# A change to a kernel

A Trainium2 kernel in Tile for eight cores. Each change is traced through the code before it is run; then its result is given, and at the end why.

## The inputs

From the reference program:

~~~python
D_MODEL = 2048
BATCH = 1
SEQ = 256
DEPTH = 2
CHUNK = 64
Q_BLOCK = 128
EPS = 1e-6
M_HEADS = 4
M_DQK = 128
M_DV = 256
F_HEADS = 8
F_DH = 128
G_HEADS = 4
G_DK = 256
G_DV = 512
G_RANK = 16
G_TAU = 16.0
D_FF = 5632
CONV_W = 3
N_EVEN = (DEPTH + 1) // 2
N_ODD = DEPTH // 2
EVEN_SIZES = (M_HEADS * M_DQK, M_HEADS * M_DQK, M_HEADS * M_DV, M_HEADS * M_DV, 2 * M_HEADS,
              F_HEADS * F_DH, F_HEADS * F_DH, F_HEADS * F_DH, F_HEADS)
EVEN_IN = sum(EVEN_SIZES)
EVEN_OUT = M_HEADS * M_DV + F_HEADS * F_DH
ODD_SIZES = (G_HEADS * G_DK, G_HEADS * G_DK, G_HEADS * G_DV, G_HEADS * G_DV, G_RANK)
ODD_IN = sum(ODD_SIZES)
ODD_OUT = G_HEADS * G_DV
kernel_name = "hybrid_mlstm_fox_gla_convffn_block"
~~~

The reference program's inputs, by name, type and shape, before any split over the cores:

~~~text
x: bfloat16 [1, 256, 2048]
c: bfloat16 [1, 2048]
ada_w: bfloat16 [2, 2048, 12288]
ada_b: bfloat16 [2, 12288]
norm_w: bfloat16 [2, 4, 2048]
even_in_w: bfloat16 [1, 2048, 6160]
m_gate_b: bfloat16 [1, 8]
m_norm_w: bfloat16 [1, 1024]
fox_f_b: bfloat16 [1, 8]
even_out_w: bfloat16 [1, 2048, 2048]
odd_in_w: bfloat16 [1, 2048, 6160]
gla_a_w2: bfloat16 [1, 16, 1024]
gla_a_b: bfloat16 [1, 1024]
gla_norm_w: bfloat16 [1, 2048]
odd_out_w: bfloat16 [1, 2048, 2048]
ffn_in_w: bfloat16 [2, 2048, 11264]
ffn_conv_w: bfloat16 [2, 3, 1, 11264]
ffn_conv_b: bfloat16 [2, 11264]
ffn_out_w: bfloat16 [2, 5632, 2048]
~~~

## The kernel

This version passes the check below. Parts that the changes do not touch are left out, as marked.

~~~python
from contextlib import ExitStack
import concourse.bass as bass
from concourse import mybir
BF = mybir.dt.bfloat16
F32 = mybir.dt.float32
I32 = mybir.dt.int32
AF = mybir.ActivationFunctionType
ALU = mybir.AluOpType
AX = mybir.AxisListType
ET = mybir.EngineType
GROUPS = [list(range(8))]
EPS = 1e-6
P = 128
TB = 128
NT = 16
# ... lines 16 to 18 left out
BIG = 1.0e30
MMT = 1.06
def input_shard_spec():
    return {}
class Order:
    def __init__(self):
# ... lines 25 to 32 stand in the diff
        while self.gens:
            g = min(self.gens, key=lambda s: (max(s[1], self.free[s[3]]), s[2], s[1]))
            self.now = max(g[1], self.free[g[3]])
# ... lines 36 to 40 left out
            cost, lat, prio = step[:3]
            if cost and g[3]:
                self.free[g[3]] = self.now + cost
            g[1] = self.now + cost + lat
            g[2] = prio
# ... lines 46 to 50 left out
def build(tc, nc, ins, outs):
    pid = nc.partition_id()
    q4 = pid % 4
    role = pid // 4
    hd = pid // 2
    od = Order()
    ready = set()
    st = ExitStack()
    with st:
        cst = st.enter_context(tc.sbuf_pool(name="cst", bufs=1))
        ring_w = st.enter_context(tc.sbuf_pool(name="ring_w", bufs=RING_W))
        ring_v = st.enter_context(tc.sbuf_pool(name="ring_v", bufs=RING_V))
        act = st.enter_context(tc.sbuf_pool(name="act", bufs=2))
        wk = st.enter_context(tc.sbuf_pool(name="wk", bufs=2))
        ps_mm = st.enter_context(tc.psum_pool(name="psmm", bufs=2))
        ps_yo = st.enter_context(tc.psum_pool(name="psyo", bufs=2))
        ps_at = st.enter_context(tc.psum_pool(name="psat", bufs=2))
        ps_st = st.enter_context(tc.psum_pool(name="psst", bufs=1))
        ps_ad = st.enter_context(tc.psum_pool(name="psad", bufs=1))
        V, S, T, G = nc.vector, nc.scalar, nc.tensor, nc.gpsimd
# ... lines 71 to 79 left out
        def load(dst, src, us):
            np = 4 if us > 2.0 else 2 if us > 1.3 else 1
            n = dst.shape[1] // np
            for p in range(np):
                sl = slice(p * n, (p + 1) * n)
# ... lines 85 to 105 left out
        def wait_for(*chunks):
            t = max(c[1] for c in chunks)
            return max(0.0, t - od.now)
# ... lines 109 to 139 left out
        def load_rest():
            nonlocal w_ea, w_eb, w_ec, w_v, w_eo, w_a0b, w_fi, w_a0c, w_fo, w_a1a, w_a1b, w_ga, w_oq, w_ok, w_ov, w_or, w_oo
            w_ea = [chunk([P, 8, 256], cols(ew, q4 * 256 + role * 1032 + 2048, 256, r), "wea") for r in half_rows]
            w_eb = chunk([P, 16, P], cols(ew, q4 * 128 * (role + 1) + role * 4104, P), "web", 2.9)
# ... lines 144 to 168 left out
            w_oq = ocols(hd * 256)
            w_ok = ocols(hd * 256 + 1024)
            w_ov = ocols(pid * 256 + 2048)
            w_or = ocols(pid * 256 + 4096)
            w_oo = [chunk([P, 2048], ins["odd_out_w"][0, bass.ds(pid * 256 + s * P, P), :], "woo") for s in range(2)]
# ... lines 174 to 180 left out
        one_f = cst.tile([P, P], F32, name="one_f")
        V.memset(one_f[:], 1.0)
        ident_f = cst.tile([P, P], F32, name="ident_f")
        upper = cst.tile([P, P], F32, name="upper")
# ... lines 185 to 188 left out
        maskd = cst.tile([P, P], F32, name="maskd")
        tri(maskd[:], zero_f[:], False, NEG)
# ... lines 191 to 193 left out
        V.tensor_scalar(nupper[:], upper[:], -1.0, None, ALU.mult)
# ... lines 195 to 201 left out
        for hf in range(2):
            nc.gpsimd.dma_start(out=xo[hf][:], in_=ins["x"][0, bass.ds(pid * NT + hf * TB, NT), :])
        mgb = cst.tile([P, 8], BF, name="mgb")
        nc.gpsimd.dma_start(out=mgb[:], in_=ins["m_gate_b"][0:1, :].to_broadcast([P, 8]))
        ffb = cst.tile([P, 8], BF, name="ffb")
        nc.gpsimd.dma_start(out=ffb[:], in_=ins["fox_f_b"][0:1, :].to_broadcast([P, 8]))
        srow = cst.tile([6, P], BF, name="srow")
        nc.gpsimd.dma_start(out=srow[0:2, :], in_=ins["m_norm_w"][0, bass.ds(q4 * 256, 256)].rearrange("(s p) -> s p", p=P))
        nc.gpsimd.dma_start(out=srow[2:4, :], in_=ins["gla_norm_w"][0, bass.ds(pid * 256, 256)].rearrange("(s p) -> s p", p=P))
        nc.gpsimd.dma_start(out=srow[4:6, :], in_=ins["gla_a_b"][0, bass.ds(hd * 256, 256)].rearrange("(s p) -> s p", p=P))
# ... lines 212 to 225 left out
        ml, fx, nml, nhml, floor, fxq, mlq = [rl[:, i:i + 1] for i in range(7)]
        V.tensor_copy(ml, rtab[:, bass.ds(pid, 1)])
        V.tensor_scalar(fx, ml, -1.0, 1.0, ALU.mult, ALU.add)
        V.tensor_scalar(nml, ml, -1.0, None, ALU.mult)
        V.tensor_scalar(nhml, ml, -0.5, None, ALU.mult)
        V.tensor_scalar(floor, fx, NEG, None, ALU.mult)
        V.tensor_scalar(fxq, fx, QS, None, ALU.mult)
        V.tensor_scalar(mlq, ml, QS, None, ALU.mult)
# ... lines 234 to 239 stand in the diff
                n = cc.remote_dma_broadcast_einops(dst, src, remote_sem=recv, repeat=pattern)
                cc.wait_inc(recv, n, acquire=[dst])
        def alltoall(dst, src, stream):
            with tc.collective(replica_groups=GROUPS, shared_outs=[dst], sems=1, stream=stream) as cc:
                (recv,) = cc.sems
# ... lines 245 to 259 stand in the diff
            t = wk.tile([P, n], F32, tag="rs_t", name="rs_t")
            for _ in range(2):
                V.scalar_tensor_tensor(t[:], y[:], -0.5, y[:], ALU.mult, ALU.mult)
# ... lines 263 to 265 left out
                V.scalar_tensor_tensor(y[:], t[:], 1.5, y[:], ALU.add, ALU.mult)
# ... lines 267 to 269 left out
        S.activation(e[:], crow[:], AF.Exp, scale=-1.0)
        V.tensor_scalar(e[:], e[:], BIG, None, ALU.min)
        S.activation(e[:], e[:], AF.Ln, bias=1.0)
        S.activation(e[:], e[:], AF.Exp, scale=-1.0)
# ... lines 274 to 278 left out
        def prep_x(hf):
# ... lines 280 to 283 left out
            S.activation(r[:], ss[:], AF.Ln, bias=epsc[:], scale=1.0 / 2048)
            S.activation(r[:], r[:], AF.Exp, scale=-0.5)
# ... lines 286 to 290 left out
        def prep_x2(hf):
            xn = xns[hf]
            xt = act.tile([P, 16, TB], BF, tag="A", name="xt")
            for g in range(2):
                pt = ptile([P, 8, TB], BF)
                for j in range(8):
                    T.transpose(pt[:, j, :], xn[:, (8 * g + j) * P:(8 * g + j + 1) * P], ident[:])
                if g == 0:
                    V.tensor_copy(xt[:, 8 * g:8 * g + 8, :], pt[:])
                else:
                    S.copy(xt[:, 8 * g:8 * g + 8, :], pt[:])
            xh[hf] = xt
        def prep_own(hf):
            m = cst.tile([P, 16, NT], F32, name="xm%d" % hf)
            pt = ptile([P, 16, NT], BF)
# ... lines 306 to 309 left out
        def gemv(parts, ntile, name):
            pa = ps_ad.tile([P, 16], F32, tag="ad", name="pad_" + name)
# ... lines 312 to 347 left out
        M = {}
        prm = cst.tile([P, 6], F32, name="prm")
        weff = cst.tile([P, 2], F32, name="weff")
        gbias = cst.tile([P, 2], F32, name="gbias")
# ... lines 352 to 367 left out
        def params_b():
            pt = ptile([P, 6], BF)
            T.transpose(pt[:], srow[:], ident[0:6, 0:6])
            V.tensor_copy(prm[:], pt[:])
            V.tensor_scalar(weff[:], prm[:, 0:2], -1.0, ml, ALU.add, ALU.mult)
            V.tensor_scalar(weff[:], weff[:], 1.0, None, ALU.add)
# ... lines 374 to 390 left out
        BULK = "bulk"
# ... lines 392 to 397 left out
        def outproj(ws, ys, hf, mid=None):
            src = act.tile([P, 8, 16, NT], BF, tag="A", name="a2as")
            pos = []
            def group(g):
                po = ptile([P, 4, TB], F32, ps_yo, "yo")
                for jj in range(4):
                    f = 4 * g + jj
                    for i, (w, y) in enumerate(zip(ws, ys)):
                        T.matmul(po[:, jj, :], lhsT=w[0][:, f * P:(f + 1) * P], rhs=y, start=(i == 0), stop=(i == len(ws) - 1))
                pos.append(po[:].rearrange("p j (s t) -> p s j t", t=NT))
                return 4 * len(ws) * 0.067
            def drain(g, rr):
# ... lines 410 to 412 left out
                else:
                    V.tensor_tensor(dst, pos[g], rr[:].rearrange("p (s t) -> p s t", t=NT).unsqueeze(2).to_broadcast([P, 8, 4, NT]), ALU.mult)
            rr = None
            if mid:
                yield group(0), 0, 0
                yield group(1), 0, 0
                rr = yield from mid
# ... lines 420 to 432 left out
            yield 0, 4.2 + (0.7 if mid else 0.0) + (1.0 if od.now < 150 else 0.0), 0
            return rcv
        def bc_t(col):
            return col.unsqueeze(2).to_broadcast([P, 16, NT])
        def bc_j(row):
            return row.unsqueeze(1).to_broadcast([P, 16, NT])
        def sumsq(sq):
            pss = ptile([P, NT], F32, ps_st, "st")
            for j in range(16):
                T.matmul(pss[:], lhsT=m2048[:], rhs=sq[:, j, :], start=(j == 0), stop=(j == 15))
            return pss
# ... lines 444 to 449 stand in the diff
            y = py[:].rearrange("p (j t) -> p j t", t=NT)
            sq = wk.tile([P, 16, NT], BF, name="sq")
            S.activation(sq[:], y, AF.Square)
            yg = wk.tile([P, 16, NT], F32, tag="M", name="yg")
# ... lines 454 to 459 stand in the diff
            yield 0.34, 0.13, 0, "dve"
            if last:
                fb = wk.tile([P, 16, NT], BF, tag="sq", name="fb")
                V.tensor_tensor(fb[:], xm[hf][:], yg[:], ALU.add)
                yield 0.34, 0.2, 0
                return fb
            V.tensor_tensor(xm[hf][:], xm[hf][:], yg[:], ALU.add)
            yield 0.34, 0.13, 0, "dve"
        def renorm(hf, a, sh, fast):
            while a not in M:
                yield 0, 0.3, 0
            sq = wk.tile([P, 16, NT], BF, name="sq")
            S.activation(sq[:], xm[hf][:], AF.Square)
# ... lines 473 to 478 stand in the diff
            yield 0.34, 0.13, 0, "dve"
            hs = act.tile([P, 16, NT], BF, name="hs")
            V.tensor_tensor(hs[:], xa[:], bc_t(M[sh]), ALU.add)
            hr = act.tile([P, 8, 16, NT], BF, tag="B", name="hr")
            allgather(hr[:].rearrange("p r j t -> p r (j t)"), hs[:].rearrange("p j t -> p (j t)"), "R p f -> S p R f", "h%d" % hf)
            yield 0.34, 4.0, BULK
            return hr
        def rhs_g(t):
            return [t[:, :, j, :] for j in range(16)]
        kT = cst.tile([P, 2, 256], BF, name="kT")
        vtok = cst.tile([P, 2, 256], BF, name="vtok")
        bm = [cst.tile([P, 2, TB], F32, name="bmA"), cst.tile([P, 2, 256], F32, name="bmB")]
        lf = cst.tile([P, 2, 2], F32, name="lf")
# ... lines 492 to 608 stand in the diff
            rr = wk.tile([P, TB], F32, name="rr")
            S.activation(rr[:], pn[:], AF.Ln, bias=epsc[:])
            S.activation(rr[:], rr[:], AF.Exp, scale=nhml)
# ... lines 612 to 618 left out
        for i in range(2):
            V.memset(ats[i][:], 0.0)
        abg = prm[:, 4:6]
# ... lines 622 to 705 stand in the diff
                             start=(t == 0), stop=(t == 1), tile_position=(0, 64 * u))
# ... lines 707 to 731 stand in the diff
                    for t in range(2):
                        T.matmul(po[:, s, :], lhsT=Sb[:, t, s * P:(s + 1) * P], rhs=x3[:, t, :], start=False, stop=(t == 1))
# ... lines 734 to 747 stand in the diff
            sn = wk.tile([1, TB], F32, tag="tmp", name="ssn")
            V.tensor_copy(sn[:], pn[:])
# ... lines 750 to 756 stand in the diff
                S.activation(rr[:], pq[:], AF.Ln, bias=epsc[:])
# ... lines 758 to 764 stand in the diff
        mTs = [cst.tile([P, 6, TB], BF, name="mT%d" % i) for i in range(2)]
        for i in range(2):
            V.memset(mTs[i][64:128, 5, :], 0.0)
        def activate(l, hf, c, pu, done):
            t0 = hf * TB
            mT = mTs[hf]
            D = "dve"
            def u(k, i):
# ... lines 773 to 778 stand in the diff
                g = wk.tile([P, TB], F32, tag="cvg", name="cvg")
                S.activation(g[:], pu[:, 1, :], AF.Identity, scale=w(kg, 2), bias=w(kg, 3))
                a = wk.tile([P, TB], F32, tag="cva", name="cva")
                S.activation(a[:], pu[:, 0, :], AF.Identity, scale=w(ka, 2), bias=w(ka, 3))
                yield 0, 1.1, 0.9, D
                V.scalar_tensor_tensor(g[:], u(kg, 1), w(kg, 1), g[:], ALU.mult, ALU.add)
                yield 0.26, 0, 0.9, D
                V.scalar_tensor_tensor(a[:], u(ka, 1), w(ka, 1), a[:], ALU.mult, ALU.add)
                yield 0.26, 0, 0.9, D
                V.scalar_tensor_tensor(g[:], u(kg, 0), w(kg, 0), g[:], ALU.mult, ALU.add)
                ge = wk.tile([P, TB], BF, name="ge")
                S.activation(ge[:], g[:], AF.Gelu_apprx_tanh)
                yield 0.26, 0, 0.9, D
                av = wk.tile([P, TB], BF, name="av")
                V.scalar_tensor_tensor(av[:], u(ka, 0), w(ka, 0), a[:], ALU.mult, ALU.add)
                yield 0.26, 0.5, 0.9, D
                V.tensor_tensor(mT[:, c, :], av[:], ge[:], ALU.mult)
                yield 0.14, 0, 0.9, D
            else:
                S.copy(uu[:, 10, t0 + 2:t0 + 2 + TB], pu[:, 0, :])
                a = wk.tile([P, TB], F32, tag="cva", name="cva")
                S.activation(a[:], pu[:, 0, :], AF.Identity, scale=w(10, 2), bias=w(10, 3))
                yield 0, 0.8, 0.9, D
                V.scalar_tensor_tensor(a[:], u(10, 1), w(10, 1), a[:], ALU.mult, ALU.add)
                yield 0.26, 0.13, 0.9, D
                V.scalar_tensor_tensor(a[:], u(10, 0), w(10, 0), a[:], ALU.mult, ALU.add)
# ... lines 805 to 808 left out
                yield 0.26, 0.6, 0.9, D
                V.tensor_tensor(mT[0:64, 5, :], a[0:64, :], ge[0:64, :], ALU.mult)
                yield 0.2, 0, 0.9, D
            done.add(c)
        def ffn(l, hf, hr):
            rhs = rhs_g(hr)
            wi = w_fi[l]
            done = set()
            if hf == 0:
                S.preload_act_table_set("gelu_apprx_tanh_and_others")
            for c in range(6):
                g = c // 3
# ... lines 821 to 827 stand in the diff
                        if part == 0:
                            yield MMT, 0, BULK
                else:
                    for j in range(16):
                        for part in range(2):
                            o = 64 * part
                            T.matmul(mmv(pu[o:o + 64, 0, :], rhs[j]), lhsT=wi[1][j // 8][part][0][:, j % 8, 256:320], rhs=rhs[j],
                                     start=(j == 0), stop=(j == 15), tile_position=(0, o))
                od.add(activate(l, hf, c, pu, done), od.now + MMT + 0.1, 0.9, None)
                yield MMT, 0, BULK
            while len(done) < 6:
                yield 0, 0.2, 0.8
            w = wait_for(*w_fo[l])
            yield 0, max(0.3, w), 0.8
# ... lines 842 to 847 stand in the diff
                    T.transpose(pt[:, j, :], fb[:, 8 * g + j, :], ident[:])
                evac(fs[:, 1024 * g:1024 * g + 1024], pt[:].rearrange("p a b -> p (a b)"))
            fo = act.tile([P, 2048], BF, tag="C", name="fo")
# ... lines 851 to 854 left out
        def half(hf):
            stage[0] = "E%d" % hf
            h = act.tile([P, 16, TB], BF, tag="B", name="h0")
            for j in range(16):
                if j % 3 != 2:
                    V.tensor_scalar(h[:, j, :], xh[hf][:, j, :], M["a_m0"][:, j:j + 1], M["sh_m0"][:, j:j + 1], ALU.mult, ALU.add)
                else:
                    S.activation(h[:, j, :], xh[hf][:, j, :], AF.Identity, bias=M["sh_m0"][:, j:j + 1], scale=M["a_m0"][:, j:j + 1])
            yield 0, 3.0, 1.0
            def named(gen, name):
                while True:
# ... lines 866 to 870 left out
                    if v[2] is BULK:
# ... lines 872 to 874 left out
            y, mid = yield from named(even(hf, h_wrap(h)), "E%d" % hf)
            ready.add("E%d" % hf)
            rc = yield from named(outproj(w_eo, [y[:, 0, :], y[:, 1, :]], hf, mid), "E%d" % hf)
            yield from named(residual(rc, hf, "gw_m0", hf == 0), "E%d" % hf)
            hr = yield from named(renorm(hf, "a_f0", "sh_f0", hf == 0), "E%d" % hf)
            while hf == 1 and "F00" not in ready:
                yield 0, 0.3, 1.0
            ys = yield from named(ffn(0, hf, hr), "F0%d" % hf)
            ready.add("F0%d" % hf)
            rc = yield from named(outproj(w_fo[0], ys, hf), "F0%d" % hf)
            if hf == 1:
                load_tail(1)
            yield from named(residual(rc, hf, "gw_f0", hf == 1), "F0%d" % hf)
            hr = yield from named(renorm(hf, "a_m1", "sh_m1", hf == 1), "F0%d" % hf)
            while hf == 1 and "state" not in ready:
                yield 0, 0.3, 1.0
            y, mid = yield from named(odd(hf, hr), "O%d" % hf)
            rc = yield from named(outproj(w_oo, [y[:, 0, :], y[:, 1, :]], hf, mid), "O%d" % hf)
            yield from named(residual(rc, hf, "gw_m1", hf == 0), "O%d" % hf)
            hr = yield from named(renorm(hf, "a_f1", "sh_f1", hf == 0), "O%d" % hf)
            while hf == 1 and "F10" not in ready:
                yield 0, 0.3, 1.0
            ys = yield from named(ffn(1, hf, hr), "F1%d" % hf)
            ready.add("F1%d" % hf)
            rc = yield from named(outproj(w_fo[1], ys, hf), "F1%d" % hf)
            fb = yield from named(residual(rc, hf, "gw_f1", hf == 1, True), "F1%d" % hf)
            yield from named(store(hf, fb), "F1%d" % hf)
# ... lines 902 to 904 left out
        def modulations():
            rcv = yield from gemv([(w_a0b, 2, 0, 6)], 6, "mod0b")
            mod = biased(rcv, 0, 2, 3, 0, 6, "mod0bm")
            M["gw_m0"] = gatew(mod[:, 0:16], 16, "gw_m0")
            M["sh_f0"] = mod[:, 16:32]
            M["a_f0"] = affine(mod[:, 32:48], 32, "a_f0")
            rcv = yield from gemv([(w_a0c, 8, 0, 2), (w_a1a, 4, 2, 4)], 6, "mod0c")
            modc = biased(rcv, 0, 5, 1, 0, 2, "mod0cm")
            M["gw_f0"] = gatew(modc[:], 48, "gw_f0")
            moda = biased(rcv, 1, 0, 2, 2, 4, "mod1am")
            M["sh_m1"] = moda[:, 0:16]
            M["a_m1"] = affine(moda[:, 16:32], 64, "a_m1")
            rcv = yield from gemv([(w_a1b, 2, 0, 8)], 8, "mod1b")
            mod = biased(rcv, 1, 2, 4, 0, 8, "mod1bm")
            M["gw_m1"] = gatew(mod[:, 0:16], 80, "gw_m1")
            M["sh_f1"] = mod[:, 16:32]
            M["a_f1"] = affine(mod[:, 32:48], 96, "a_f1")
            M["gw_f1"] = gatew(mod[:, 48:64], 112, "gw_f1")
        def startup():
# ... lines 924 to 927 left out
            while True:
# ... lines 929 to 938 left out
            mod = biased(rcv, 0, 0, 2, 0, 4, "mod0am")
            M["sh_m0"] = mod[:, 0:16]
            M["a_m0"] = affine(mod[:, 16:32], 0, "a_m0")
            od.add(half(0), od.now + 0.5, 0)
# ... lines 943 to 958 stand in the diff
        od.add(startup(), 4.0, 0)
        od.run()
~~~

## The check

Each version is built for the chip and then run in the instruction-level simulator with its race detector on. The run must end, and the outputs must be finite and agree with the reference within bounds. A version can fail by a data race, a semaphore race, a deadlock, NaN or inf, wrong values, a read of memory that it has not written, or a refusal by the build. The simulator fills memory that was never written with NaN and refuses most reads of bytes that still belong to an earlier tile. Tile gives a tile its slot at its first write; tiles of one tag take their slots in the order in which the code first writes them, while other ready work may be reordered; a deadlock over slots is found when the kernel is built.

## Change 1, to the kernel above

~~~diff
--- before.py
+++ after.py
@@ -25,8 +25,11 @@
         self.now = 0.0
         self.free = {"pe": 0.0, "dve": 0.0, None: 0.0}
         self.gens = []
+        self.held = {"at": 0, "mm": 0, "st": 0}
     def add(self, gen, ready=0.0, prio=0, eng="pe"):
         self.gens.append([gen, ready, prio, eng])
+    def room(self, tag):
+        return self.held[tag] < (1 if tag == "st" else 2)
     def use(self, eng, t):
         self.free[eng] = max(self.free[eng], self.now) + t
     def run(self):
@@ -234,6 +237,13 @@
         def ptile(shape, dt=F32, pool=None, tag="at"):
             return (pool or ps_at).tile(shape, dt, tag=tag, name="p%s_%s" % (tag, stage[0]))
         stage = ["init"]
+        def bank(tag, prio):
+            while not od.room(tag):
+                yield 0, 0.1, prio
+        def hold(tag):
+            od.held[tag] += 1
+        def release(tag):
+            od.held[tag] -= 1
         def allgather(dst, src, pattern, stream):
             with tc.collective(replica_groups=GROUPS, shared_outs=[dst], sems=1, stream=stream) as cc:
                 (recv,) = cc.sems
@@ -245,15 +255,18 @@
                 n = cc.remote_dma_broadcast_einops(dst, src, remote_sem=recv, rearrange="R p S f -> S p R f")
                 cc.wait_inc(recv, n, acquire=[dst])
         def rsqrt(src, n, fast):
+            hold("st")
             y = wk.tile([P, n], F32, tag="rs_y", name="rs_y")
             if fast:
                 S.activation(y[:], src, AF.Ln, bias=epsc[:])
                 S.activation(y[:], y[:], AF.Exp, scale=-0.5)
+                release("st")
                 yield 0.25, 0.8, 0, "dve"
                 return y
             yield 0.25, 0.15, 0, "dve"
             v = wk.tile([P, n], F32, tag="rs_v", name="rs_v")
             V.tensor_scalar(v[:], src, EPS, None, ALU.add)
+            release("st")
             yield 0.08, 0.13, 0, "dve"
             V.tensor_scalar(y[:].bitcast(I32), v[:].bitcast(I32), -0.5, float(0x5F3759DF), ALU.mult, ALU.add)
             yield 0.08, 0.13, 0, "dve"
@@ -444,6 +457,7 @@
         def residual(rcv, hf, gw, fast, last=False):
             while gw not in M:
                 yield 0, 0.3, 0
+            yield from bank("st", 0)
             py = ptile([P, 256], F32, ps_st, "st")
             for r in range(8):
                 T.matmul(py[:], lhsT=ident[:], rhs=rcv[:, r, :], start=(r == 0), stop=(r == 7))
@@ -454,6 +468,7 @@
             V.tensor_tensor(yg[:], y, bc_t(M[gw]), ALU.mult)
             od.use("dve", 0.34)
             yield 1.06, 0.8, 0
+            yield from bank("st", 0)
             pss = sumsq(sq)
             r = yield from rsqrt(pss[:], NT, fast)
             V.tensor_tensor(yg[:], yg[:], bc_j(r[:]), ALU.mult)
@@ -473,6 +488,7 @@
             xa = wk.tile([P, 16, NT], F32, tag="xa", name="xa")
             V.tensor_tensor(xa[:], xm[hf][:], bc_t(M[a]), ALU.mult)
             yield 0.34, 0.2, 0
+            yield from bank("st", 0)
             pss = sumsq(sq)
             r = yield from rsqrt(pss[:], NT, fast)
             V.tensor_tensor(xa[:], xa[:], bc_j(r[:]), ALU.mult)
@@ -492,117 +508,175 @@
         def even(hf, h):
             sl = slice(hf * TB, (hf + 1) * TB)
             ns = (hf + 1) * TB
+            D = "dve"
+            done = set()
             w = wait_for(w_g)
             if w:
                 yield 0, w, BULK
+            yield from bank("at", BULK)
             pz = ptile([P, 12])
+            hold("at")
             for j in range(16):
                 T.matmul(pz[:, 0:8], lhsT=h[:, j, :], rhs=w_g[0][:, j, :], start=(j == 0), stop=(j == 15))
-            z = wk.tile([P, 2], F32, name="z")
-            c0 = q4 * (role + 1)
-            V.tensor_tensor(z[:, 0:1], pz[:, bass.ds(c0, 1)], gbias[:, 0:1], ALU.add)
-            V.tensor_tensor(z[:, 1:2], pz[:, bass.ds(q4 * (role + 1) + 4 - role * 3, 1)], gbias[:, 1:2], ALU.add)
-            az = wk.tile([P, 2], F32, name="az")
-            S.activation(az[:], z[:], AF.Abs)
-            S.activation(az[:], az[:], AF.Exp, scale=-1.0)
-            S.activation(az[:], az[:], AF.Ln, bias=1.0)
-            ls = wk.tile([P, 2], F32, name="ls")
-            V.scalar_tensor_tensor(ls[:], z[:], 0.0, az[:], ALU.min, ALU.subtract)
-            dl = wk.tile([P, 1], F32, name="dl")
-            V.tensor_tensor(dl[:], ls[:, 0:1], ls[:, 1:2], ALU.subtract)
-            V.scalar_tensor_tensor(lf[:, hf, 0:1], dl[:], fx, ls[:, 1:2], ALU.mult, ALU.add)
-            V.tensor_copy(lf[:, hf, 1:2], ls[:, 1:2])
             ii = wk.tile([P, 1], F32, name="ii")
-            V.tensor_tensor(ii[:], z[:, 0:1], ml, ALU.mult)
+            def gates():
+                z = wk.tile([P, 2], F32, name="z")
+                c0 = q4 * (role + 1)
+                V.tensor_tensor(z[:, 0:1], pz[:, bass.ds(c0, 1)], gbias[:, 0:1], ALU.add)
+                V.tensor_tensor(z[:, 1:2], pz[:, bass.ds(q4 * (role + 1) + 4 - role * 3, 1)], gbias[:, 1:2], ALU.add)
+                release("at")
+                az = wk.tile([P, 2], F32, name="az")
+                S.activation(az[:], z[:], AF.Abs)
+                S.activation(az[:], az[:], AF.Exp, scale=-1.0)
+                S.activation(az[:], az[:], AF.Ln, bias=1.0)
+                yield 0.3, 1.0, 0.4, D
+                ls = wk.tile([P, 2], F32, name="ls")
+                V.scalar_tensor_tensor(ls[:], z[:], 0.0, az[:], ALU.min, ALU.subtract)
+                V.tensor_tensor(ii[:], z[:, 0:1], ml, ALU.mult)
+                dl = wk.tile([P, 1], F32, name="dl")
+                V.tensor_tensor(dl[:], ls[:, 0:1], ls[:, 1:2], ALU.subtract)
+                V.tensor_copy(lf[:, hf, 1:2], ls[:, 1:2])
+                V.scalar_tensor_tensor(lf[:, hf, 0:1], dl[:], fx, ls[:, 1:2], ALU.mult, ALU.add)
+                yield 0.55, 0.1, 0.4, D
+                done.add("gates")
+            od.add(gates(), od.now + 0.5 + 0.2, 0.4, D)
             yield 0.5, wait_for(*w_ea), BULK
+            yield from bank("mm", BULK)
             pa = ptile([P, 2, TB], F32, ps_mm, "mm")
+            hold("mm")
             for s in range(2):
                 project(pa[:, s, :], lambda j: w_ea[j // 8][0][:, j % 8, s * P:(s + 1) * P], h)
                 if s == 0:
-                    yield MMT + 0.5 * (1 - hf), 0, BULK
+                    yield MMT, 0, BULK
             tq = wk.tile([P, 2, TB], F32, tag="tq", name="tq")
-            V.tensor_scalar(tq[:], pa[:], fxq, None, ALU.mult)
             og = wk.tile([P, 2, TB], F32, tag="og", name="og")
-            S.activation(og[:], pa[:], AF.Exp, scale=nml)
+            def outgate():
+                V.tensor_scalar(tq[:], pa[:], fxq, None, ALU.mult)
+                S.activation(og[:], pa[:], AF.Exp, scale=nml)
+                release("mm")
+                yield 0.3, 0.6, 0.5, D
+                V.tensor_scalar(og[:], og[:], BIG, ml, ALU.min, ALU.mult)
+                S.activation(og[:], og[:], AF.Ln, bias=1.0)
+                S.activation(og[:], og[:], AF.Exp, scale=-1.0)
+                yield 0.3, 1.2, 0.5, D
+                V.tensor_tensor(og[:], og[:], weff[:].unsqueeze(2).to_broadcast([P, 2, TB]), ALU.mult)
+                yield 0.34, 0, 0.5, D
+            od.add(outgate(), od.now + MMT + 0.2, 0.4, D)
             yield MMT, 0, BULK
-            pb = ptile([P, 2, TB])
+            while "gates" not in done:
+                yield 0, 0.1, BULK
+            yield from bank("at", BULK)
+            pbf = ptile([P, 2 * TB + 2])
+            hold("at")
+            pb = pbf[:, 0:2 * TB].rearrange("p (s t) -> p s t", s=2)
+            pf = pbf[:, 2 * TB:2 * TB + 2]
             for s in range(2):
                 if hf == 1:
                     T.matmul(pb[:, s, :], lhsT=lf[:, 0, s:s + 1].to_broadcast([P, P]), rhs=none_f[:], start=True, stop=False)
                 T.matmul(pb[:, s, :], lhsT=lf[:, hf, s:s + 1].to_broadcast([P, P]), rhs=nupper[:], start=(hf == 0), stop=False)
                 T.matmul(pb[:, s, :], lhsT=ii[:].to_broadcast([P, P]), rhs=ident_f[:], start=False, stop=True)
-            pf = ptile([P, 2])
             if hf == 1:
-                T.matmul(pf[:], lhsT=one_f[:], rhs=lf[:, 0, :], start=True, stop=False)
-            T.matmul(pf[:], lhsT=upper[:], rhs=lf[:, hf, :], start=(hf == 0), stop=True)
-            V.tensor_tensor(bm[hf][:, :, ns - TB:ns], pb[:], maskd[:].unsqueeze(1).to_broadcast([P, 2, P]), ALU.add)
-            if hf == 0:
-                S.copy(bm[1][:, :, 0:TB], pb[:])
+                T.matmul(pf, lhsT=one_f[:], rhs=lf[:, 0, :], start=True, stop=False)
+            T.matmul(pf, lhsT=upper[:], rhs=lf[:, hf, :], start=(hf == 0), stop=True)
             Fc = wk.tile([P, 2], F32, name="Fc")
-            V.tensor_copy(Fc[:], pf[:])
-            yield 1.2, wait_for(w_eb), BULK
+            def bias_rows():
+                V.tensor_tensor(bm[hf][:, :, ns - TB:ns], pb, maskd[:].unsqueeze(1).to_broadcast([P, 2, P]), ALU.add)
+                if hf == 0:
+                    S.copy(bm[1][:, :, 0:TB], pb)
+                V.tensor_copy(Fc[:], pf)
+                release("at")
+                yield 0.45, 0, 0.4, D
+            od.add(bias_rows(), od.now + 1.2 + 0.5 * hf + 0.2, 0.4, D)
+            yield 1.2 + 0.5 * hf, wait_for(w_eb), BULK
+            yield from bank("mm", BULK)
             pq2 = ptile([P, 2, TB], F32, ps_mm, "mm")
+            hold("mm")
             project(pq2[:, 0, :], lambda j: w_eb[0][:, j, :], h)
             yield MMT, wait_for(w_ec), BULK
             project(pq2[:, 1, :], lambda j: w_ec[0][:, j, :], h)
             qT = wk.tile([P, 2, TB], BF, name="qT")
-            V.scalar_tensor_tensor(qT[:], pq2[:, 0:1, :].to_broadcast([P, 2, TB]), mlq, tq[:], ALU.mult, ALU.add)
-            tk = wk.tile([P, TB], F32, tag="tmp", name="tk")
-            V.tensor_scalar(tk[:], pq2[:, 0, :], fx, None, ALU.mult)
-            V.scalar_tensor_tensor(kT[:, 0, sl], pq2[:, 1, :], ml, tk[:], ALU.mult, ALU.add)
-            S.copy(kT[:, 1, sl], pq2[:, 1, :])
+            def qk():
+                V.scalar_tensor_tensor(qT[:], pq2[:, 0:1, :].to_broadcast([P, 2, TB]), mlq, tq[:], ALU.mult, ALU.add)
+                tk = wk.tile([P, TB], F32, tag="tmp", name="tk")
+                V.tensor_scalar(tk[:], pq2[:, 0, :], fx, None, ALU.mult)
+                yield 0.6, 0.13, 0.3, D
+                V.scalar_tensor_tensor(kT[:, 0, sl], pq2[:, 1, :], ml, tk[:], ALU.mult, ALU.add)
+                S.copy(kT[:, 1, sl], pq2[:, 1, :])
+                release("mm")
+                yield 0.26, 0.3, 0.3, D
+                done.add("qk")
+            od.add(qk(), od.now + MMT + 0.2, 0.3, D)
             yield MMT, wait_for(*w_v), BULK
+            yield from bank("mm", BULK)
             pv = ptile([P, 256], F32, ps_mm, "mm")
             for j in range(16):
                 T.matmul(pv[:], lhsT=h[:, j, :], rhs=w_v[j // 8][0][:, j % 8, :], start=(j == 0), stop=(j == 15))
             S.copy(vtok[:, hf, :], pv[:])
+            yield 2.1, 0, 0
+            while "qk" not in done:
+                yield 0, 0.1, 0
+            yield from bank("at", 0)
             pq = ptile([P, 2, 256])
+            hold("at")
             for s in range(2):
                 T.matmul(pq[:, s, 0:ns], lhsT=qT[:, s, :], rhs=kT[:, s, 0:ns], start=True, stop=True)
+            yield 0.25, 0.25, 0, D
             L = wk.tile([P, 2, 256], F32, tag="L", name="L")
             V.scalar_tensor_tensor(L[:, :, 0:ns], pq[:, :, 0:ns], fx, bm[hf][:], ALU.mult, ALU.add)
+            Mt = wk.tile([P, 2, 256], F32, tag="M", name="M")
+            S.activation(Mt[:, :, 0:ns], pq[:, :, 0:ns], AF.Identity, scale=ml, bias=fx)
+            release("at")
+            yield 0.4 + 0.27 * hf, 0.13, 0, D
             mx = wk.tile([P, 8], F32, name="mx")
             V.tensor_reduce(mx[:, 0:2], L[:, :, 0:ns], AX.X, ALU.max)
+            yield 0.33 + 0.27 * hf, 0.13, 0, D
             V.tensor_scalar(mx[:, 2:4], mx[:, 0:2], floor, -1.0, ALU.max, ALU.mult)
-            Mt = wk.tile([P, 2, 256], F32, tag="M", name="M")
-            S.activation(Mt[:, :, 0:ns], pq[:, :, 0:ns], AF.Identity, scale=ml, bias=fx)
             W = wk.tile([P, 2, 256], F32, tag="W", name="W")
             for s in range(2):
                 S.activation(W[:, s, 0:ns], L[:, s, 0:ns], AF.Exp, bias=mx[:, 2 + s:3 + s])
             eg = wk.tile([P, 2], F32, name="eg")
             V.tensor_tensor(eg[:], mx[:, 2:4], Fc[:], ALU.subtract)
             S.activation(eg[:], eg[:], AF.Exp, scale=ml)
-            V.tensor_scalar(og[:], og[:], BIG, ml, ALU.min, ALU.mult)
-            S.activation(og[:], og[:], AF.Ln, bias=1.0)
-            S.activation(og[:], og[:], AF.Exp, scale=-1.0)
-            yield 2.1 + 0.3, 2.0 + 0.5 * hf, 0
+            yield 0.25, 0.9 + 0.2 * hf, 0, D
             for s in range(2):
                 V.scalar_tensor_tensor(W[:, s, 0:ns], W[:, s, 0:ns], 1.0, Mt[:, s, 0:ns], ALU.mult, ALU.mult, accum_out=mx[:, 4 + s:5 + s])
             V.tensor_scalar(eg[:], eg[:], ml, None, ALU.mult)
+            yield 0.6 + 0.27 * hf, 0.1, 0, D
             V.scalar_tensor_tensor(mx[:, 6:8], mx[:, 4:6], -1.0, mx[:, 4:6], ALU.mult, ALU.max)
+            yield 0.07, 0.12, 0, D
             V.tensor_tensor(mx[:, 6:8], mx[:, 6:8], eg[:], ALU.max)
+            yield 0.07, 0.12, 0, D
             V.reciprocal(mx[:, 6:8], mx[:, 6:8])
+            yield 0.07, 0.12, 0, D
             sn = wk.tile([P, 2, 256], BF, name="sn")
             for s in range(2):
                 V.tensor_scalar(sn[:, s, 0:ns], W[:, s, 0:ns], mx[:, 6 + s:7 + s], None, ALU.mult)
-            yield 0, 1.9 + 0.3 * hf, 0
+            yield 0.26 + 0.2 * hf, 0.15, 0
+            yield from bank("at", 0)
             ptr = ptile([P, 2, 256], BF)
+            hold("at")
             for s in range(2):
                 for b in range(hf + 1):
                     T.transpose(ptr[:, s, b * TB:(b + 1) * TB], sn[:, s, b * TB:(b + 1) * TB], ident[:])
+            yield 0.2, 0.25, 0, D
             sT = wk.tile([P, 2, 256], BF, name="sT")
             V.tensor_copy(sT[:, :, 0:ns], ptr[:, :, 0:ns])
-            V.tensor_tensor(og[:], og[:], weff[:].unsqueeze(2).to_broadcast([P, 2, TB]), ALU.mult)
-            yield 0.3, 0.6, 0
+            release("at")
+            yield 0.2 + 0.13 * hf, 0.15, 0
+            yield from bank("at", 0)
             ph = ptile([P, 2, TB])
+            hold("at")
             for s in range(2):
                 for b in range(hf + 1):
                     T.matmul(ph[:, s, :], lhsT=vtok[:, b, s * P:(s + 1) * P], rhs=sT[:, s, b * TB:(b + 1) * TB], start=(b == 0), stop=(b == hf))
+            yield 0.2 + 0.13 * hf, 0.2, 0, D
             y = wk.tile([P, 2, TB], BF, name="ymix")
             V.tensor_tensor(y[:], ph[:], og[:], ALU.mult)
             sq = wk.tile([P, 2, TB], BF, name="hsq")
             S.activation(sq[:], ph[:], AF.Square)
-            yield 0.3, 0.45, 0
+            release("at")
+            yield 0.34, 0.25, 0
+            yield from bank("st", 0)
             pn = ptile([P, TB], F32, ps_st, "st")
             for s in range(2):
                 T.matmul(pn[:], lhsT=m256[:], rhs=sq[:, s, :], start=(s == 0), stop=(s == 1))
@@ -622,84 +696,138 @@
         gnw = prm[:, 2:4]
         def odd(hf, hr):
             rhs = rhs_g(hr)
+            D = "dve"
+            done = set()
             w = wait_for(w_ga)
             if w:
                 yield 0, w, BULK
+            yield from bank("at", BULK)
             pg = ptile([16, TB], F32)
             project(pg[:], lambda j: w_ga[0][:, j, :], rhs)
             ga = wk.tile([16, TB], BF, name="ga")
-            V.tensor_copy(ga[:], pg[:])
+            S.copy(ga[:], pg[:])
             hc = act.tile([P, 16, TB], BF, tag="A", name="hc")
-            V.tensor_copy(hc[:].rearrange("p j (r t) -> p r j t", t=NT), hr[:])
+            hv = hc[:].rearrange("p j (r t) -> p r j t", t=NT)
+            def copy_h():
+                for g in range(4):
+                    V.tensor_copy(hv[:, 2 * g:2 * g + 2], hr[:, 2 * g:2 * g + 2])
+                    yield 0.3, 0, 0.7, D
             yield MMT, wait_for(*w_oq), BULK
             def qkproj(wt, dst, scale):
+                yield from bank("mm", BULK)
                 pp = ptile([P, 2, TB], F32, ps_mm, "mm")
+                hold("mm")
                 for t in range(2):
                     project(pp[:, t, :], lambda j: wt[j // 8][0][:, j % 8, t * P:(t + 1) * P], rhs)
                     if t == 0:
                         yield MMT, 0, BULK
                 S.activation(dst[:], pp[:], AF.Copy, scale=scale)
-            qT = wk.tile([P, 2, TB], BF, tag="qT", name="oqT")
-            yield from qkproj(w_oq, qT, 1.0 / 16.0)
+                release("mm")
+            yield from bank("at", BULK)
             pz = ptile([P, 2, TB])
+            hold("at")
             for t in range(2):
                 T.matmul(pz[:, t, :], lhsT=aw2[:, t * P:(t + 1) * P], rhs=ga[:], start=True, stop=True)
-            z = wk.tile([P, 2, TB], F32, tag="L", name="oz")
-            V.tensor_tensor(z[:], pz[:], abg.unsqueeze(2).to_broadcast([P, 2, TB]), ALU.add)
-            az = wk.tile([P, 2, TB], F32, tag="W", name="oaz")
-            S.activation(az[:], z[:], AF.Abs)
-            S.activation(az[:], az[:], AF.Exp, scale=-1.0)
-            S.activation(az[:], az[:], AF.Ln, bias=1.0)
+            qT = wk.tile([P, 2, TB], BF, tag="qT", name="oqT")
+            k_T = wk.tile([P, 2, TB], BF, name="okT")
+            q1 = wk.tile([P, 2, TB], BF, tag="sn", name="q1")
+            k1 = wk.tile([P, 2, TB], BF, tag="sT", name="k1")
+            x2 = wk.tile([P, 2, TB], BF, name="x2")
+            x3 = wk.tile([P, 2, TB], BF, name="x3")
+            IT = 1.0 / 16.0
+            def decay():
+                z = wk.tile([P, 2, TB], F32, tag="L", name="oz")
+                V.tensor_tensor(z[:], pz[:], abg.unsqueeze(2).to_broadcast([P, 2, TB]), ALU.add)
+                release("at")
+                az = wk.tile([P, 2, TB], F32, tag="W", name="oaz")
+                S.activation(az[:], z[:], AF.Abs)
+                S.activation(az[:], az[:], AF.Exp, scale=-1.0)
+                S.activation(az[:], az[:], AF.Ln, bias=1.0)
+                yield 0.34, 1.7, 0.4, D
+                V.scalar_tensor_tensor(z[:], z[:], 0.0, az[:], ALU.min, ALU.subtract)
+                yield 0.34, 0.13, 0.4, D
+                cum = wk.tile([P, 2, TB], F32, tag="M", name="cum")
+                for t in range(2):
+                    V.tensor_tensor_scan(cum[:, t, :], one_f[:], z[:, t, :], 0.0, ALU.mult, ALU.add)
+                    yield 0.3, 0.13 * t, 0.4, D
+                d1 = wk.tile([P, 4, 64], F32, tag="tq", name="d1")
+                cv = cum[:].rearrange("p t (u i) -> p (t u) i", i=64)
+                V.tensor_tensor(d1[:], cv, cv[:, :, 31:32].to_broadcast([P, 4, 64]), ALU.subtract)
+                yield 0.34, 0.13, 0.4, D
+                V.tensor_scalar(d1[:], d1[:], 640.0, -640.0, ALU.min, ALU.max)
+                e1 = wk.tile([P, 2, TB], BF, name="e1")
+                e2 = wk.tile([P, 2, TB], BF, name="e2")
+                d1f = d1[:].rearrange("p (t u) i -> p t (u i)", t=2)
+                S.activation(e1[:], d1f, AF.Exp, scale=IT)
+                S.activation(e2[:], d1f, AF.Exp, scale=-IT)
+                yield 0.26, 0, 0.4, D
+                d2 = wk.tile([P, 2, TB], F32, tag="xa", name="d2")
+                V.tensor_tensor(d2[:], cum[:], cum[:, :, 63:64].to_broadcast([P, 2, TB]), ALU.subtract)
+                yield 0.34, 0.13, 0.4, D
+                V.scalar_tensor_tensor(d2[:], d2[:], -1.0, d2[:], ALU.mult, ALU.min)
+                e3 = wk.tile([P, 2, TB], BF, name="e3")
+                S.activation(e3[:], d2[:], AF.Exp, scale=IT)
+                e4 = wk.tile([P, 2, TB], BF, name="e4")
+                yield 0.34, 0, 0.4, D
+                if hf == 0:
+                    d3 = wk.tile([P, 2, TB], F32, tag="tq", name="d3")
+                    V.tensor_tensor(d3[:], cum[:], cum[:, :, 127:128].to_broadcast([P, 2, TB]), ALU.subtract)
+                    S.activation(e4[:], d3[:], AF.Exp, scale=-IT)
+                    yield 0.34, 0, 0.4, D
+                else:
+                    S.activation(e4[:], cum[:], AF.Exp, scale=IT)
+                while "qk" not in done:
+                    yield 0, 0.1, 0.4, D
+                V.tensor_tensor(q1[:], qT[:], e1[:], ALU.mult)
+                yield 0.2, 0, 0.4, D
+                V.tensor_tensor(k1[:], k_T[:], e2[:], ALU.mult)
+                yield 0.2, 0, 0.4, D
+                V.tensor_tensor(x2[:, :, 0:64], k_T[:, :, 0:64], e3[:, :, 0:64], ALU.mult)
+                V.tensor_tensor(x2[:, :, 64:128], qT[:, :, 64:128], e3[:, :, 64:128], ALU.mult)
+                yield 0.26, 0, 0.4, D
+                V.tensor_tensor(x3[:], k_T[:] if hf == 0 else qT[:], e4[:], ALU.mult)
+                yield 0.2, 0.1, 0.4, D
+                done.add("x")
+            od.add(decay(), od.now + 0.2 + 0.2, 0.4, D)
+            od.add(copy_h(), od.now + 2.0, 0.7, D)
+            yield from qkproj(w_oq, qT, 1.0 / 16.0)
             yield MMT + 0.2, wait_for(*w_ok), BULK
-            V.scalar_tensor_tensor(z[:], z[:], 0.0, az[:], ALU.min, ALU.subtract)
-            cum = wk.tile([P, 2, TB], F32, tag="M", name="cum")
-            for t in range(2):
-                V.tensor_tensor_scan(cum[:, t, :], one_f[:], z[:, t, :], 0.0, ALU.mult, ALU.add)
-            IT = 1.0 / 16.0
-            d1 = wk.tile([P, 4, 64], F32, tag="tq", name="d1")
-            cv = cum[:].rearrange("p t (u i) -> p (t u) i", i=64)
-            V.tensor_tensor(d1[:], cv, cv[:, :, 31:32].to_broadcast([P, 4, 64]), ALU.subtract)
-            V.tensor_scalar(d1[:], d1[:], 640.0, -640.0, ALU.min, ALU.max)
-            k_T = wk.tile([P, 2, TB], BF, name="okT")
             yield from qkproj(w_ok, k_T, 1.0)
-            e1 = wk.tile([P, 2, TB], BF, name="e1")
-            e2 = wk.tile([P, 2, TB], BF, name="e2")
-            d1f = d1[:].rearrange("p (t u) i -> p t (u i)", t=2)
-            S.activation(e1[:], d1f, AF.Exp, scale=IT)
-            S.activation(e2[:], d1f, AF.Exp, scale=-IT)
-            d2 = wk.tile([P, 2, TB], F32, tag="xa", name="d2")
-            V.tensor_tensor(d2[:], cum[:], cum[:, :, 63:64].to_broadcast([P, 2, TB]), ALU.subtract)
-            V.scalar_tensor_tensor(d2[:], d2[:], -1.0, d2[:], ALU.mult, ALU.min)
-            e3 = wk.tile([P, 2, TB], BF, name="e3")
-            S.activation(e3[:], d2[:], AF.Exp, scale=IT)
-            e4 = wk.tile([P, 2, TB], BF, name="e4")
-            if hf == 0:
-                V.tensor_tensor(d2[:], cum[:], cum[:, :, 127:128].to_broadcast([P, 2, TB]), ALU.subtract)
-                S.activation(e4[:], d2[:], AF.Exp, scale=-IT)
-            else:
-                S.activation(e4[:], cum[:], AF.Exp, scale=IT)
-            q1 = wk.tile([P, 2, TB], BF, tag="sn", name="q1")
-            V.tensor_tensor(q1[:], qT[:], e1[:], ALU.mult)
-            k1 = wk.tile([P, 2, TB], BF, tag="sT", name="k1")
-            V.tensor_tensor(k1[:], k_T[:], e2[:], ALU.mult)
-            x2 = wk.tile([P, 2, TB], BF, name="x2")
-            V.tensor_tensor(x2[:, :, 0:64], k_T[:, :, 0:64], e3[:, :, 0:64], ALU.mult)
-            V.tensor_tensor(x2[:, :, 64:128], qT[:, :, 64:128], e3[:, :, 64:128], ALU.mult)
-            x3 = wk.tile([P, 2, TB], BF, name="x3")
-            V.tensor_tensor(x3[:], k_T[:] if hf == 0 else qT[:], e4[:], ALU.mult)
-            yield MMT, wait_for(*w_or), BULK
+            yield MMT, 0.6, BULK
+            done.add("qk")
+            yield 0, wait_for(*w_or), BULK
+            yield from bank("mm", BULK)
             pr = ptile([P, 2, TB], F32, ps_mm, "mm")
+            hold("mm")
             for s in range(2):
                 project(pr[:, s, :], lambda j: w_or[j // 8][0][:, j % 8, s * P:(s + 1) * P], rhs)
-                yield MMT, 0, BULK
-            eo = wk.tile([P, 2, TB], F32, tag="W", name="eo")
-            S.activation(eo[:], pr[:], AF.Exp, scale=-1.0)
-            prs = wk.tile([P, 2, TB], F32, tag="L", name="prs")
-            S.copy(prs[:], pr[:])
-            V.tensor_scalar(eo[:], eo[:], BIG, None, ALU.min)
-            S.activation(eo[:], eo[:], AF.Ln, bias=1.0)
-            S.activation(eo[:], eo[:], AF.Exp, scale=-1.0)
+                if s == 0:
+                    yield MMT, 0, BULK
+            gg = wk.tile([P, 2, TB], F32, tag="og", name="gg")
+            def outgate():
+                eo = wk.tile([P, 2, TB], F32, tag="W", name="eo")
+                S.activation(eo[:], pr[:], AF.Exp, scale=-1.0)
+                prs = wk.tile([P, 2, TB], F32, tag="L", name="prs")
+                S.copy(prs[:], pr[:])
+                release("mm")
+                yield 0, 0.6, 0.5, D
+                V.tensor_scalar(eo[:], eo[:], BIG, None, ALU.min)
+                S.activation(eo[:], eo[:], AF.Ln, bias=1.0)
+                S.activation(eo[:], eo[:], AF.Exp, scale=-1.0)
+                yield 0.26, 1.2, 0.5, D
+                for s in range(2):
+                    V.scalar_tensor_tensor(gg[:, s, :], prs[:, s, :], gnw[:, s:s + 1], eo[:, s, :], ALU.mult, ALU.mult)
+                    yield 0.26, 0, 0.5, D
+            od.add(outgate(), od.now + MMT + 0.2, 0.5, None)
+            yield MMT, 0, BULK
+            while "x" not in done:
+                yield 0, 0.1, BULK
+            while od.held["at"]:
+                yield 0, 0.1, BULK
             pa = ptile([P, TB])
+            hold("at")
+            if hf == 0:
+                hold("at")
             for u in range(2):
                 for t in range(2):
                     T.matmul(pa[64 * u:64 * u + 64, 64 * u:64 * u + 64], lhsT=k1[:, t, 64 * u:64 * u + 64], rhs=q1[:, t, 64 * u:64 * u + 64],
@@ -707,25 +835,35 @@
             for t in range(2):
                 T.matmul(pa[0:64, 64:128], lhsT=x2[:, t, 0:64], rhs=x2[:, t, 64:128], start=(t == 0), stop=(t == 1), tile_position=(0, 0))
             at = ats[hf]
-            V.tensor_tensor(at[0:64, :], pa[0:64, :], upper[0:64, :], ALU.mult)
-            V.tensor_tensor(at[64:128, 64:128], pa[64:128, 64:128], upper[64:128, 64:128], ALU.mult)
+            k3 = cst.tile([P, 256], BF, name="k3") if hf == 0 else None
+            pk = ptile([P, 256], BF) if hf == 0 else None
             if hf == 0:
-                pk = ptile([P, 256], BF)
                 for t in range(2):
                     T.transpose(pk[:, t * P:(t + 1) * P], x3[:, t, :], ident[:])
-                k3 = cst.tile([P, 256], BF, name="k3")
-                V.tensor_copy(k3[:], pk[:])
+            def masked():
+                V.tensor_tensor(at[0:64, :], pa[0:64, :], upper[0:64, :], ALU.mult)
+                V.tensor_tensor(at[64:128, 64:128], pa[64:128, 64:128], upper[64:128, 64:128], ALU.mult)
+                release("at")
+                yield 0.35, 0, 0.4, D
+                if hf == 0:
+                    V.tensor_copy(k3[:], pk[:])
+                    release("at")
+                    yield 0.3, 0, 0.4, D
+                done.add("at")
+            od.add(masked(), od.now + 0.5 + 0.2, 0.4, D)
             yield 0.5, wait_for(*w_ov), BULK
+            yield from bank("mm", BULK)
             pv = ptile([P, 256], F32, ps_mm, "mm")
             for j in range(16):
                 T.matmul(pv[:], lhsT=hc[:, j, :], rhs=w_ov[j // 8][0][:, j % 8, :], start=(j == 0), stop=(j == 15))
             vt = wk.tile([P, 256], BF, name="ovt")
             S.copy(vt[:], pv[:])
-            gg = wk.tile([P, 2, TB], F32, tag="og", name="gg")
-            for s in range(2):
-                V.scalar_tensor_tensor(gg[:, s, :], prs[:, s, :], gnw[:, s:s + 1], eo[:, s, :], ALU.mult, ALU.mult)
-            yield 2.1, 0.4, 0
+            yield 2.1, 0.5, 0
+            while "at" not in done:
+                yield 0, 0.1, 0
+            yield from bank("at", 0)
             po = ptile([P, 2, TB])
+            hold("at")
             for s in range(2):
                 T.matmul(po[:, s, :], lhsT=vt[:, s * P:(s + 1) * P], rhs=at[:], start=True, stop=(hf == 0))
                 if hf == 1:
@@ -734,14 +872,20 @@
             sq = wk.tile([P, 2, TB], BF, name="hsq")
             S.activation(sq[:], po[:], AF.Square)
             y = wk.tile([P, 2, TB], BF, name="ymix")
-            V.tensor_tensor(y[:], gg[:], po[:], ALU.mult)
             if hf == 0:
+                yield from bank("at", 0)
                 pS = ptile([P, 2, 256])
                 for t in range(2):
                     T.matmul(pS[:, t, :], lhsT=k3[:, t * P:(t + 1) * P], rhs=vt[:], start=True, stop=True)
                 S.copy(Sb[:], pS[:])
                 ready.add("state")
-            yield 0.5 + (0.3 if hf == 0 else 0.0), 0.4 + wait_for(*w_oo), 0
+            def gated():
+                V.tensor_tensor(y[:], gg[:], po[:], ALU.mult)
+                release("at")
+                yield 0.34, 0, 0.3, D
+            od.add(gated(), od.now + 0.5, 0.3, D)
+            yield 0.4 + (0.2 if hf == 0 else 0.1), 0.3, 0
+            yield from bank("st", 0)
             pn = ptile([1, TB], F32, ps_st, "st")
             for s in range(2):
                 T.matmul(pn[:], lhsT=m512[:], rhs=sq[:, s, :], start=(s == 0), stop=(s == 1))
@@ -750,7 +894,8 @@
             sr = wk.tile([8, TB], F32, tag="tmp", name="ssr")
             allgather(sr[:], sn[:], "R p f -> S (R p) f", "h%d" % hf)
             def norm():
-                yield 0, 3.0, 0
+                yield 0, 2.5, 0
+                yield from bank("st", 0)
                 pq = ptile([P, TB], F32, ps_st, "st")
                 T.matmul(pq[:], lhsT=pm[:], rhs=sr[:], start=True, stop=True)
                 rr = wk.tile([P, TB], F32, name="rr")
@@ -758,7 +903,7 @@
                 S.activation(rr[:], rr[:], AF.Exp, scale=-0.5)
                 yield 0.3, 0.6, 0
                 return rr
-            yield 0.15, 0, 0
+            yield 0.15, 0.3 + wait_for(*w_oo), 0
             return y, norm()
         uu = cst.tile([P, 11, 258], BF, name="uu")
         V.memset(uu[:, :, 0:2], 0.0)
@@ -773,6 +918,7 @@
                 return uu[:, k, t0 + i:t0 + i + TB]
             def w(k, i):
                 return cw[:, k, 4 * l + i:4 * l + i + 1]
+            release("mm")
             if c < 5:
                 S.copy(uu[:, c:c + 6:5, t0 + 2:t0 + 2 + TB], pu[:])
                 ka, kg = c, c + 5
@@ -821,7 +967,9 @@
                 w = wait_for(*[k for r in wi[g] for k in r])
                 if w:
                     yield 0, w, BULK
+                yield from bank("mm", BULK)
                 pu = ptile([P, 2, TB], F32, ps_mm, "mm")
+                hold("mm")
                 if c < 5:
                     for part in range(2):
                         project(pu[:, part, :], lambda j: wi[g][j // 8][part][0][:, j % 8, (c - 3 * g) * P:(c - 3 * g + 1) * P], rhs)
@@ -842,6 +990,7 @@
             return [mTs[hf][:, c, :] for c in range(6)]
         def store(hf, fb):
             fs = act.tile([NT, 2048], BF, tag="A", name="fs")
+            yield from bank("at", 0)
             for g in range(2):
                 pt = ptile([NT, 8, P], BF)
                 for j in range(8):
@@ -943,16 +1092,20 @@
             od.add(second(), od.now + 5.2, 0)
             od.add(modulations(), od.now + 8.0, 0)
             yield 0, 9.0, 1
+            yield from bank("at", 1)
             prep_own(0)
             params_b()
             load_conv()
             yield 0, 24.0, 1
+            yield from bank("at", 1)
             params_c()
         def second():
             prep_xn(1)
             yield 0.7, 0.3, 0.5
+            yield from bank("at", 0.5)
             prep_x2(1)
             yield 3.0, 0.8, 0.5
+            yield from bank("at", 0.5)
             prep_own(1)
             yield 0.5, 0, 0.5
             yield from half(1)
~~~

### Trace

1. The hunks, in order.
 - `Order` gains `held` and `room`: limit 2 for "at" and "mm", 1 for "st", equal to the `bufs` of `ps_at`, `ps_mm` and `ps_st`.
 - `bank`, `hold` and `release` are new emission-time helpers; no semaphore is touched.
 - `rsqrt`, `residual` and `renorm` guard tag "st".
 - `even` moves Vector and Scalar work into `gates`, `outgate`, `bias_rows` and `qk`; `pb` and `pf` merge into `pbf`.
 - `odd` does the same with `copy_h`, `decay`, `outgate`, `masked` and `gated`; `d3` takes tag "tq".
 - `norm`, `activate`, `ffn`, `store`, `startup` and `second` get guards.

2. Does the counter match the slots? Take "mm". `pa` in `even`: held 0 to 1. While `outgate` is pending, `pq2` needs held < 2, so it may take the second slot, and held becomes 2. `pv` then waits in `bank("mm", BULK)` until `outgate` or `qk` runs `release("mm")`. `outgate` reads `pa` twice before its release. `qk` releases after its last read of `pq2[:, 1, :]`. `pv` is not held, but its matmuls and `S.copy(vtok...)` have no yield between them. The counts agree.

3. `activate` calls `release("mm")` before it reads `pu`. Can another generator enter between? For c < 5, `S.copy(uu...)` and both `S.activation` reads come before the first yield; for c = 5 the copy and the activation do too. The early decrement is invisible to anyone else.

4. "st": `residual` checks the bank, writes `py`, and emits `Square` and the multiply by `gw` with no yield. It checks again before `sumsq(sq)`; `rsqrt` then holds at its first statement. The fast path reads `src` in `Ln` and releases; the slow path releases after the `V.tensor_scalar(v[:], src, ...)`. `pn` and `pq` are consumed without a yield as well. Held goes 0, 1, 0, and the limit is 1.

5. "at" in `odd`, hf = 0: `pz` raises held, and `decay` lowers it right after its only read. `while od.held["at"]` then requires 0, `pa` and `pk` add 2, and `masked` releases each after its reads. `po` adds 1, then `bank("at", 0)` waits for a second slot while `po` stays held. Is that hold-and-wait a cycle? The other holders are the other half's `pz`, `pbf`, `pq`, `ptr` and `ph`. Each is released by a Vector step or by its own generator without asking for another bank. No cycle closes. For hf = 1 there is no second request.

6. Two tiles behind one check: `store` checks once and makes two `pt`. With one other bank held, the first `pt` takes the free slot and `evac` frees it for the second. The first `pt`'s `evac` never depends on the held tile's reader, so the build has an order. `prep_x2` has the same shape.

7. `pbf` is [128, 258] F32, 1032 bytes, inside one 2 KiB bank. Three groups now share it. The Trainium skill's PSUM page states that a first matmul clears the written bits of the whole bank × quadrants, but not the data. Do any groups interleave? For s = 0 all matmuls run to `stop=True`, then s = 1, then `pf`. For hf = 1 each has its own `start=True` first and is complete before the next starts. The cleared bits belong to finished sums, so the data stays right.

8. Names and first writes in `even`. `ii` is written in `gates` and read by the `pb` matmuls after `while "gates" not in done`. `lf` is written there too, both columns, before `done.add`. `kT` and `qT` are read by `pq` after "qk" is in `done`. Those are closed by flags.

9. `tq`, `og`, `bm` and `Fc` have no flag. `tq` is written by `outgate`, ready 1.26 after the second `w_ea` projection at T, and read by `qk`, ready no earlier than about T + 1.06 + 1.2 + 1.06 + 1.26 = T + 4.6. `run` picks by `max(s[1], self.free[s[3]])`, then by priority, so `qk` (0.3) could overtake `outgate` (0.4) only if the Vector model were booked 3 µs beyond T + 1.26. `bias_rows` has a margin of more than 4 µs before `L` reads `bm`. `og` needs its third step before `y = ph * og`, after one score, softmax and transpose round. Nothing printed books Vector that far ahead.

10. `odd`: `q1`, `k1`, `x2` and `x3` are guarded by "x", while `qT` and `k_T` are guarded by "qk" inside `decay`. `ats` and `k3` are guarded by "at". `Sb` still precedes "state". These close.

11. Unflagged in `odd`: `hc`, `gg` and `y`. `copy_h` starts at +2.0 and takes four 0.3 steps; `pv` reads `hc` only after two q/k pairs, the gate pair and "x", over 6 µs on. Its priority 0.7 is beaten by `decay`, but `decay` leaves gaps (1.7, then 0.13 each, then the wait for "qk").

12. `gg`: from T, the second `w_or` projection, `outgate` starts at T + 1.26 and writes `gg[:, 1]` near T + 3.6. `gated` comes after 1.06 + 0.5 + 2.6 + 0.5, about T + 4.7. The margin is about 1 µs, and `gated` has the better priority. `masked` books up to 0.65 early, inside `outgate`'s own latencies.

13. `y`: `gated` is ready at +0.5 after `po`, and `outproj` group 0 reads `y` at about +1.25 (hf = 1) or later. The margin is about 0.75 µs. The other half is then normally in `ffn`, whose Vector steps have priority 0.9 and last 0.26 at most, so the delay stays below that. A miss would read an unwritten `ymix`; the left-out lines of `run` prevent an exact replay.

14. Slot cycles in `wk` with two slots. In one half "L" goes `z` then `prs`, "W" goes `az` then `eo`, "tq" goes `d1` then `d3`. Each second tile depends on no unfinished use that in turn depends on it: `e1` and `e2` read `d1` before `d3` is written, and `z`'s scans do not need `prs`. Across halves each keeps one live tile in each of these three tags. "tmp" can hold `tk` of one half with `sn` and `sr` of the other; `tk`'s reader needs only `pq2` and `kT`, so it can run and free the slot.

15. Legality: every PSUM read stays on Vector or Scalar, with no GpSimd operand. `S.copy(ga[:], pg[:])` is a legal PSUM read. Vector operations with a PSUM input have only one such tensor input. Splitting `hv` into `2 * g:2 * g + 2` for g = 0..3 covers ranks 0..7 exactly. SBUF growth is nil, since `d3` reuses a tag.

16. Forecast: bank counts match and no slot cycle appears. The riskiest access is `outproj`'s read of `y`, written by `gated`, with `gg` next; both are ordered only by modelled time. The line that carries `y` is `od.add(gated(), od.now + 0.5, 0.3, D)` against the later `yield 0.15, 0.3 + wait_for(*w_oo), 0`. The modelled margins hold, so a pass is expected, with an unwritten read the main alternative.

Verdict before the run: it passes the check (chance of passing: 73 in 100).

### Result

The version read memory that it had not written, or went out of bounds.

~~~text
concourse.bass_interp.WorkerFailure: Worker process crashed during simulation: 1 (exit code 1), 2 (exit code 1), 3 (exit code 1), 4 (exit code 1), 5 (exit code 1), 6 (exit code 1), 7 (exit code 1), 8 (exit code 1)
Worker 1 raised RuntimeError: Attempt to read data for sbuf tensor weff_224 (id: 43) accessed memory that's uninitialized
(The other workers' errors are in this exception's `raised`, and on stderr.)
~~~

## Trying a fix

The message says that worker 1 read weff_224 before anything wrote it. weff is written only in params_b, which startup calls after `yield 0, 9.0, 1` and a bank check. half(0) starts 0.5 later than the same point; its yields 3.0, 0.5 and 1.06 and outgate's 1.26, 0.9 and 1.5 bring the weff multiply to about 8.7, when weights cause no wait. The read is thus emitted before the writer. Moving that multiply into outgate set it off; it used to follow the score softmax. A repair can order both emissions by a flag whatever the modelled times, and pass the order on to the reader of og. The same unflagged hand-over exists for tq, bm, Fc, hc, gg and y. The og wait stands before the bank request for ph, so no half keeps that bank while startup needs one.

~~~diff
--- before.py
+++ after.py
@@ -553,4 +553,5 @@
             def outgate():
                 V.tensor_scalar(tq[:], pa[:], fxq, None, ALU.mult)
+                done.add("tq")
                 S.activation(og[:], pa[:], AF.Exp, scale=nml)
                 release("mm")
@@ -560,5 +561,8 @@
                 S.activation(og[:], og[:], AF.Exp, scale=-1.0)
                 yield 0.3, 1.2, 0.5, D
+                while "weff" not in ready:
+                    yield 0, 0.1, 0.5, D
                 V.tensor_tensor(og[:], og[:], weff[:].unsqueeze(2).to_broadcast([P, 2, TB]), ALU.mult)
+                done.add("og")
                 yield 0.34, 0, 0.5, D
             od.add(outgate(), od.now + MMT + 0.2, 0.4, D)
@@ -585,4 +589,5 @@
                     S.copy(bm[1][:, :, 0:TB], pb)
                 V.tensor_copy(Fc[:], pf)
+                done.add("bias")
                 release("at")
                 yield 0.45, 0, 0.4, D
@@ -597,4 +602,6 @@
             qT = wk.tile([P, 2, TB], BF, name="qT")
             def qk():
+                while "tq" not in done:
+                    yield 0, 0.1, 0.3, D
                 V.scalar_tensor_tensor(qT[:], pq2[:, 0:1, :].to_broadcast([P, 2, TB]), mlq, tq[:], ALU.mult, ALU.add)
                 tk = wk.tile([P, TB], F32, tag="tmp", name="tk")
@@ -622,4 +629,6 @@
                 T.matmul(pq[:, s, 0:ns], lhsT=qT[:, s, :], rhs=kT[:, s, 0:ns], start=True, stop=True)
             yield 0.25, 0.25, 0, D
+            while "bias" not in done:
+                yield 0, 0.1, 0, D
             L = wk.tile([P, 2, 256], F32, tag="L", name="L")
             V.scalar_tensor_tensor(L[:, :, 0:ns], pq[:, :, 0:ns], fx, bm[hf][:], ALU.mult, ALU.add)
@@ -664,4 +673,6 @@
             release("at")
             yield 0.2 + 0.13 * hf, 0.15, 0
+            while "og" not in done:
+                yield 0, 0.1, 0
             yield from bank("at", 0)
             ph = ptile([P, 2, TB])
@@ -713,4 +724,5 @@
                     V.tensor_copy(hv[:, 2 * g:2 * g + 2], hr[:, 2 * g:2 * g + 2])
                     yield 0.3, 0, 0.7, D
+                done.add("hc")
             yield MMT, wait_for(*w_oq), BULK
             def qkproj(wt, dst, scale):
@@ -819,4 +831,5 @@
                     V.scalar_tensor_tensor(gg[:, s, :], prs[:, s, :], gnw[:, s:s + 1], eo[:, s, :], ALU.mult, ALU.mult)
                     yield 0.26, 0, 0.5, D
+                done.add("gg")
             od.add(outgate(), od.now + MMT + 0.2, 0.5, None)
             yield MMT, 0, BULK
@@ -853,4 +866,6 @@
             od.add(masked(), od.now + 0.5 + 0.2, 0.4, D)
             yield 0.5, wait_for(*w_ov), BULK
+            while "hc" not in done:
+                yield 0, 0.1, BULK
             yield from bank("mm", BULK)
             pv = ptile([P, 256], F32, ps_mm, "mm")
@@ -881,5 +896,8 @@
                 ready.add("state")
             def gated():
+                while "gg" not in done:
+                    yield 0, 0.1, 0.3, D
                 V.tensor_tensor(y[:], gg[:], po[:], ALU.mult)
+                done.add("y")
                 release("at")
                 yield 0.34, 0, 0.3, D
@@ -905,4 +923,6 @@
                 return rr
             yield 0.15, 0.3 + wait_for(*w_oo), 0
+            while "y" not in done:
+                yield 0, 0.1, 0
             return y, norm()
         uu = cst.tile([P, 11, 258], BF, name="uu")
@@ -1096,4 +1116,5 @@
             prep_own(0)
             params_b()
+            ready.add("weff")
             load_conv()
             yield 0, 24.0, 1
~~~

The weff multiply is now emitted only after params_b, and every deferred result printed above has a flag before its reader, so no emission can precede its writer. No tile or bank is added. The new risk is a poll that never ends: each producer needs no resource that its waiting reader withholds. Left-out scheduler lines and another early read that this fault hid, perhaps of a constant from params_c, remain the doubts. Chance of passing: 79 in 100.

The patched version passed the check.

The run confirms that the "weff" flag removes the unwritten read; it cures the fault, though nothing was run on a chip. The other flags only follow data dependencies, no part of the change is given up, and no run tested them alone. "every deferred result printed above has a flag before its reader" is false: `done` is made anew in each call, so `even(1)` has no printed flag for half 0's `lf`, `kT` and `bm[1]`.

## Why change 1 failed

The rule comes from the code and the run: emission order decides, so Tile sees no earlier write for the read to depend on. Before the change, `half(0)` emitted this product after the softmax, near t+16.2 by its own yields from `startup`'s moment t, well past t+9.0; only that margin protected it. By the code a chip would be harmed too, since the product would use whatever bytes `weff` held.

The trace in hindsight. Step 8, headed "Names and first writes in `even`", listed `ii`, `lf`, `kT` and `qT` but not `weff`. Step 9 timed `outgate` against the readers of `tq` and `og` and never against the writer of `weff`. The trace treated a buffer made at startup as ready, though the hunk showing `startup` printed `yield 0, 9.0, 1` ahead of `params_b()`. Step 16 therefore ranked `y` and `gg` as riskiest. Step 8's "Those are closed by flags" is also too wide: it holds within one call of `even`, but half 1 reads half 0's part of `lf` and `kT`, and no printed flag orders that.

Step 12 is also loose. `masked` starts at T+1.76 and, with `pk`, books Vector to T+2.41, while `outgate`'s second step is due at T+1.86. It outranks `outgate` (0.4 against 0.5), so for hf = 0 the second `gg` write moves to about T+4.13 and the margin against T+4.66 is about 0.5, not 1. The patched version orders `gg` and `y` by flags, so its pass does not test those margins.

To carry over. When a change moves a read into a separately scheduled generator, list every operand of the moved instruction, including parameters set at startup. Check that a flag, or the order of the code within one generator, and not only modelled time, puts each one's first write before it.
